# A change to a kernel

A Trainium2 kernel in raw Bass. Each change is traced through the code before it is run; then its result is given, and at the end why.

## The inputs

From the reference program:

~~~python
D_MODEL = 1024
BATCH = 1
SEQ = 256
DEPTH = 2
HEAD_DIM = 64
ATT_WIDTH = D_MODEL // 2
ATT_HEADS = ATT_WIDTH // HEAD_DIM
SG_WIDTH = D_MODEL // 4
SG_GROUPS = 4
SG_GROUP_DIM = SG_WIDTH // SG_GROUPS
CONV_WIDTH = D_MODEL // 4
MIX_WIDTH = ATT_WIDTH + SG_WIDTH + CONV_WIDTH
Q_OFF = 0
K_OFF = Q_OFF + ATT_WIDTH
V_OFF = K_OFF + ATT_WIDTH
SGU_OFF = V_OFF + ATT_WIDTH
SGV_OFF = SGU_OFF + SG_WIDTH
CA_OFF = SGV_OFF + SG_WIDTH
CG_OFF = CA_OFF + CONV_WIDTH
IN_COLS = CG_OFF + CONV_WIDTH
MOBA_BLOCK = 256
MOBA_TOPK = 3
Q_CHUNK = 128
SG_CHUNK = 128
CONV_TAPS = 31
ROPE_THETA = 10000.0
N_EXPERTS = 16
N_EXPERT_GROUPS = 4
EXPERTS_PER_GROUP = N_EXPERTS // N_EXPERT_GROUPS
TOP_K = 2
D_EXPERT = D_MODEL // 2
LN_EPS = 1e-5
NEG = -1e30
DEEPNORM_ALPHA = (2.0 * DEPTH) ** 0.25
DEEPNORM_BETA = (8.0 * DEPTH) ** -0.25
kernel_name = "hymba_moba_gmlp_conformer_grouped_moe"
_drawn_inputs = setup_inputs
def setup_inputs(seed: int = 0) -> dict:
    key = jax.random.key(seed)
    ks = jax.random.split(key, 24)
    f32 = jnp.float32
    nrm = lambda k, shape, sc: jax.random.normal(k, shape, f32) * sc
    gain = lambda k, shape: 1.0 + 0.02 * jax.random.normal(k, shape, f32)
    return {
        "x": jax.random.normal(ks[0], (BATCH, SEQ, D_MODEL), f32),
        "ln_in_g": gain(ks[1], (D_MODEL,)),
        "ln_in_b": nrm(ks[2], (D_MODEL,), 0.02),
        "w_in": nrm(ks[3], (DEPTH, D_MODEL, IN_COLS), D_MODEL ** -0.5),
        "w_out": nrm(ks[4], (DEPTH, MIX_WIDTH, D_MODEL), MIX_WIDTH ** -0.5 * DEEPNORM_BETA),
        "sg_ln_g": gain(ks[5], (DEPTH, SG_WIDTH)),
        "sg_ln_b": nrm(ks[6], (DEPTH, SG_WIDTH), 0.02),
        "sg_w": nrm(ks[7], (DEPTH, SG_GROUPS, SG_CHUNK, SG_CHUNK), SG_CHUNK ** -0.5),
        "sg_b": gain(ks[8], (DEPTH, SG_GROUPS, SG_CHUNK)),
        "conv_w": nrm(ks[9], (DEPTH, CONV_TAPS, CONV_WIDTH), CONV_TAPS ** -0.5),
        "conv_b": nrm(ks[10], (DEPTH, CONV_WIDTH), 0.02),
        "conv_ln_g": gain(ks[11], (DEPTH, CONV_WIDTH)),
        "conv_ln_b": nrm(ks[12], (DEPTH, CONV_WIDTH), 0.02),
        "ln_mix_g": gain(ks[13], (DEPTH, D_MODEL)),
        "ln_mix_b": nrm(ks[14], (DEPTH, D_MODEL), 0.02),
        "w_router": nrm(ks[15], (D_MODEL, N_EXPERTS), D_MODEL ** -0.5),
        "router_bias": nrm(ks[16], (N_EXPERTS,), 0.01),
        "w_gate": nrm(ks[17], (DEPTH, N_EXPERTS, D_MODEL, D_EXPERT), D_MODEL ** -0.5),
        "w_up": nrm(ks[18], (DEPTH, N_EXPERTS, D_MODEL, D_EXPERT), D_MODEL ** -0.5),
        "w_down": nrm(ks[19], (DEPTH, N_EXPERTS, D_EXPERT, D_MODEL), D_EXPERT ** -0.5 * DEEPNORM_BETA),
        "ln_ffn_g": gain(ks[20], (DEPTH, D_MODEL)),
        "ln_ffn_b": nrm(ks[21], (DEPTH, D_MODEL), 0.02),
    }
def setup_inputs(seed=0):
    import zlib
    import numpy as np
    out = dict(_drawn_inputs(seed))
    spreads = {}
    factors = {'sg_ln_g': 14.596,
     'sg_ln_b': 17.202,
     'sg_b': 4.627,
     'conv_b': 3.012,
     'conv_ln_g': 4.413,
     'conv_ln_b': 8.0}
    for name, (base, spread) in spreads.items():
        noise = np.random.default_rng([zlib.crc32(name.encode()), seed]).standard_normal(out[name].shape)
        drawn = base * np.exp(spread * noise) if base else spread * noise
        out[name] = __import__('jax').numpy.asarray(drawn.astype(out[name].dtype))
    for name, factor in factors.items():
        out[name] = (out[name] * factor).astype(out[name].dtype)
    return out
~~~

## The kernel

This version passes the check below. Parts that the changes do not touch are left out, as marked.

~~~python
import math
from contextlib import ExitStack
import numpy as np
import concourse.bass as bass
from concourse import mybir
ALU = mybir.AluOpType
ACT = mybir.ActivationFunctionType
AX_X = mybir.AxisListType.X
AX_XY = mybir.AxisListType.XY
F32 = mybir.dt.float32
BF16 = mybir.dt.bfloat16
I32 = mybir.dt.int32
F32R = mybir.dt.float32r
P = 128
SEQ = 256
TB = SEQ // P
D = 1024
KC = D // P
DEPTH = 2
HD = 64
HEADS = 8
ATT = HEADS * HD
SG = 256
GROUPS = 4
CV = 256
CB = CV // P
TAPS = 31
PAD = TAPS - 1
EXPERTS = 16
EGROUPS = 4
PER_GROUP = EXPERTS // EGROUPS
DE = 512
FC = DE // P
PAIRS = EXPERTS // 2
SLOTS = 64
ROUNDS = SEQ // SLOTS
EPS = 1e-5
NEG = -1e30
ALPHA = (2.0 * DEPTH) ** 0.25
SCALE = HD ** -0.5
BANK = 512
STRIP = 32
UNIT = 4096
RING = 9
MORE_RING = 8
SLABS = 5 + 2
PAIR_UNITS = 6
LAYER_UNITS = SLABS + PAIR_UNITS * PAIRS
SLAB_COLS = [2048, 0, 512, 1536, 1024]
GROUP = 4
TURNS = GROUP * PAIR_UNITS // MORE_RING
ITERS = PAIRS // GROUP
assert GROUP * PAIR_UNITS % MORE_RING == 0
KEEP_START, KEEP_ROUTER, KEEP_SLOTS, KEEP_TURN = 14, 18, 6, 12
GATHER_BANKS = (0, 1, 4, 6)
COMB_BANKS, LAST_COMB_BANKS = (7, 4, 7, 4), (7, 4, 2, 3)
TURNED = 4 * TB
TR_ACT, TR_DVE = TURNED + 3, TURNED + 1
T_WRT = 0
T_COS = T_WRT + KC * STRIP
T_SIN, T_IOTA, T_TIE, T_ID, T_FOLD = T_COS + 64, T_COS + 128, T_COS + 192, T_COS + 208, T_COS + 336
COL_NORMS = 2 * DEPTH
T_COL = T_FOLD + EXPERTS
T_TAPS = T_COL + COL_NORMS * 2 * KC
T_SGB = T_TAPS + CB * (DEPTH * TAPS + DEPTH)
T_BIAS = T_SGB + DEPTH * GROUPS
T_COLS = T_BIAS + EXPERTS
ROUTER_COLS = DEPTH * KC * STRIP
OUT_CHUNKS = [4, 5, 6, 7, 0, 1, 2, 3]
SPLITS = 6
SPLITS_AHEAD = 3
IN_AHEAD = (9, 15)
V_SPLIT = (KC // 2, KC)
IN_CHUNKS = tuple(3 * KC + v for v in V_SPLIT)
IN_DONE = (0, IN_CHUNKS[0], sum(IN_CHUNKS))
LN_TILES = 4 * TB
# ... lines 77 to 90 left out
    cols = t[:, T_COL:T_TAPS].reshape(P, COL_NORMS, 2, KC)
# ... lines 92 to 103 left out
def order_table():
    r = np.arange(P)
    t = np.zeros((P, 3 * P), np.float32)
    t[:, 0:P] = r[:, None] < r[None, :]
    t[:, 2 * P:3 * P] = np.where(r[None, :] > r[:, None], np.float32(NEG), np.float32(0))
    return t
# ... lines 110 to 125 left out
def trunk(nc, x, units, small_cols, order_cols, ln_rows, branch_rows, sgw_cols, out):
    with ExitStack() as ctx:
        def sb(name, shape, dt=F32):
            return ctx.enter_context(nc.sbuf_tensor(name, [P] + shape, dt))
        def sem(name):
            return ctx.enter_context(nc.semaphore(name))
        bank = [ctx.enter_context(nc.psum_tensor(f"bank{i}", [P, BANK], F32)) for i in range(8)]
# ... lines 133 to 186 left out
        slot = sb("slot", [TB, EXPERTS])
# ... lines 188 to 203 left out
        orders = area_b[:, 0:3 * P]
# ... lines 205 to 229 left out
        xe = nc.alloc_sbuf_tensor_at("xe", [P, KC, GROUP * P], F32, offset=xT_at)
        pick = nc.alloc_sbuf_tensor_at("pick", [P, TB, GROUP * P], F32R, offset=area_a_at + 8192)
        back = nc.alloc_sbuf_tensor_at("back", [P, TB, P], F32R, offset=area_b_at + 1024)
        n_hi = nc.alloc_sbuf_tensor_at("n_hi", [P, TB, D], F32R, offset=uv_at)
        n_lo = nc.alloc_sbuf_tensor_at("n_lo", [P, TB, D], F32R, offset=uv_at + 4 * TB * D)
# ... lines 235 to 237 left out
        iota = loaded[:, T_IOTA:T_IOTA + SLOTS]
# ... lines 239 to 313 left out
        class Pass:
            def __init__(self, name, used_sem, landed_sems, unit0, used0, pair0, rounds):
                self.ring = RING if name == "main" else MORE_RING
                self.unit0 = unit0
                self.load0 = unit0
                self.used0 = used0
                self.pair0 = pair0
                self.main = name == "main"
                self.rounds = rounds
                self.used = used_sem
                self.landed = landed_sems
        def moe_sems(name):
            return {k: sem(f"{name}_{k}") for k in (
                "pick", "pick_w", "gathered", "xe", "pick_t", "back", "slot_gate", "silu", "hid", "hid_t", "hidT",
                "gate_done", "y_hi", "y_lo", "comb", "added", "stats")}
        main_sems = moe_sems("moe")
        passes = []
        for l in range(DEPTH):
            m = Pass("main", used, landed, l * LAYER_UNITS + SLABS, l * LAYER_UNITS + SLABS, l * PAIRS, 1)
            m.s = main_sems
            more_used = sem(f"more{l}_used")
            more_landed = [sem(f"more{l}_landed{i}") for i in range(MORE_RING)]
            o = Pass("more", more_used, more_landed, 0, MORE_RING, 0, ROUNDS - 1)
            o.s = moe_sems(f"more{l}")
            o.s["renumber"] = sem(f"more{l}_renumber")
            passes.append((m, o))
        def unit_at(n):
            return ring[:, n % RING, :]
        def wait_unit(pe, n):
            pe.wait_ge(landed[n % RING], 16 * (n // RING + 1))
        def bcast_row(ap1d, n):
            return ap1d.rearrange("(a n) -> a n", a=1).to_broadcast([P, n])
        block = ctx.enter_context(nc.Block())
        @block.sync
        def _(sp):
# ... lines 349 to 351 left out
            def load_slab(l, i, n):
                if n >= RING:
                    sp.wait_ge(used, n - RING + 1)
                src = units[l, i]
                if n == 0:
                    sp.dma_start(unit_at(n)[:, 0:UNIT // 2], src[:, 0:UNIT // 2]).then_inc(first_half_in, 16)
                    sp.dma_start(unit_at(n)[:, UNIT // 2:], src[:, UNIT // 2:]).then_inc(landed[0], 16)
                else:
                    sp.dma_start(unit_at(n), src).then_inc(landed[n % RING], 16)
            def load_pairs(l, ps, pairs, rnd, it):
                for j in range(pairs):
                    for u in range(PAIR_UNITS):
# ... lines 364 to 372 left out
                        else:
                            src = units[l, bass.ds(it * (GROUP * PAIR_UNITS) + (SLABS + k), 1)].rearrange("o p n -> p (o n)")
                        sp.dma_start(ring[:, at, :], src).then_inc(ps.landed[at], 16)
            for l in range(DEPTH):
                main, more = passes[l]
# ... lines 378 to 387 left out
                with sp.If(n > SLOTS):
                    sp.wait_ge(used, (l + 1) * LAYER_UNITS)
                    sp.sem_inc(more.used, MORE_RING)
                    with sp.Fori(0, ROUNDS - 1) as rnd:
                        with sp.Fori(0, ITERS) as it:
                            load_pairs(l, more, GROUP, rnd, it)
                    sp.wait_ge(more.used, MORE_RING + (ROUNDS - 1) * PAIRS * PAIR_UNITS)
            sp.wait_ge(result_ready, 1)
            sp.dma_start(out[0, 0:P, :], h[:, 0, :]).then_inc(out_done, 16)
# ... lines 397 to 402 left out
        def _(pe):
            def keep_clock(at, n):
                for _ in range(n):
                    pe.matmul(bank[at][:, :], ones_bf[:, :], ones_bf[:, :].unsqueeze(1).to_broadcast([P, 4, P]),
                              start=True, stop=True)
            def turn(src, b):
                for half in range(2):
                    dst = bank[2 * b + half]
                    for c in range(4):
                        mm = pe.transpose(dst[:, c * P:(c + 1) * P], src[:, b, (4 * half + c) * P:(4 * half + c + 1) * P], ident)
                    mm.then_inc(tr_pe, 1)
            def sum_strips():
                for n in range(DEPTH):
                    for c in range(KC):
                        q = c % 4 * STRIP
                        mm = pe.matmul(bank[5][q:q + STRIP, 2 * n:2 * n + 2], w_rt[:, c, :], col_par[:, 2 * n + 1, :, c],
                                       start=c < 4, stop=c >= 4)
                mm.then_inc(shift_pe, 1)
            def sum_rows():
                pe.wait_ge(shift_copied, 1)
                for n in range(DEPTH):
                    for i in range(2):
                        at = (2 * n + i) * EXPERTS
                        mm = pe.matmul(bank[7][:, at:at + EXPERTS], strip_sums[:, n, i:i + 1].to_broadcast([P, P]), fold,
                                       start=True, stop=True)
                mm.then_inc(shift_pe, 1)
            def wait_xT(l, b):
                pe.wait_ge(tr_act, TR_ACT * l + TURNED + 2 + b)
                if b == TB - 1:
                    pe.wait_ge(tr_dve, TR_DVE * (l + 1))
# ... lines 433 to 446 left out
            def in_product(l, i, b):
# ... lines 448 to 454 left out
                else:
# ... lines 456 to 462 left out
                    for k, (x, w) in enumerate(((xi_hi[l], w_hi), (xi_lo[l], w_hi), (xi_hi[l], w_lo))):
                        mm = pe.matmul(dst[:, :], x[:, c, b * P:(b + 1) * P], w,
                                       start=c == 0 and k == 0, stop=c == KC - 1 and k == 2)
                        if b == TB - 1 and k == 1:
                            mm.then_inc(in_chunk_used, 1)
                if last:
                    mm.then_inc(used, 1)
                return mm
            def experts(l, ps, pairs, rnd, it):
                s = ps.s
                pairs_before = rnd * PAIRS + it * GROUP
                groups_before = rnd * ITERS + it
                def nth(name, j, k=1, per=1):
                    pe.wait_ge(s[name], pairs_before * per + ((ps.pair0 + j) * per + k))
                def nth_group(name, g, k, per):
                    pe.wait_ge(s[name], groups_before * per + ((ps.pair0 // GROUP + g) * per + k))
                def landed_unit(k):
                    at = (ps.unit0 + k) % ps.ring
                    turns = rnd * (ITERS * TURNS * 16) + it * (TURNS * 16)
                    pe.wait_ge(ps.landed[at], turns + 16 * ((ps.load0 + k) // ps.ring + 1))
                    return ring[:, at, :]
                def first_gather(part):
                    for b in range(TB):
                        nth_group("pick", 0, b + 1, TB)
                        pe.wait_ge(n_hi_ready if part is n_hi else n_lo_ready, TB * l + b + 1)
                        for c in range(4):
                            mm = pe.matmul(bank[GATHER_BANKS[c]][:, :], part[:, b, c * P:(c + 1) * P], pick[:, b, :],
                                           start=b == 0 and part is n_hi, stop=b == TB - 1 and part is n_lo)
                            if b == TB - 1 and part is n_lo:
                                mm.then_inc(s["gathered"], 1)
                def gather(g, chunks):
                    for c in chunks:
                        if c >= 2:
                            nth_group("xe", g, c - 1, KC)
                        elif c == 0 and g:
                            nth("back", GROUP * g - 1)
                            nth("slot_gate", GROUP * g - 1)
                        for b in range(TB):
                            if c == 0:
                                nth_group("pick", g, b + 1, TB)
                            for part in (n_hi, n_lo):
                                mm = pe.matmul(bank[c % 2][:, :], part[:, b, c * P:(c + 1) * P], pick[:, b, :],
                                               start=b == 0 and part is n_hi, stop=b == TB - 1 and part is n_lo)
                        mm.then_inc(s["gathered"], 1)
                def turn_pick(j):
                    nth("pick_w", j)
                    for b in range(TB):
                        mm = pe.transpose(bank[j % 2][:, b * P:(b + 1) * P], pick_w[:, b, :], ident)
                    mm.then_inc(s["pick_t"], 1)
                def gate_up(j):
                    g, at = j // GROUP, (j % GROUP) * P
                    for u in range(4):
                        if ps.main and j == 0:
                            if u in (1, 2):
                                gather(0, (2 * u + 2, 2 * u + 3))
                        elif j % GROUP == 0 and u == 2:
                            gather(g, range(4, KC))
                        w = landed_unit(PAIR_UNITS * j + u).rearrange("p (c m e n) -> p c m e n", c=2, m=2, e=2)
                        for c, m in (((0, 0), (0, 1), (1, 0), (1, 1)) if u < 3 else ((0, 0), (1, 0), (0, 1), (1, 1))):
                            k = 2 * u + c
                            if j % GROUP == 0 and m == 0:
                                nth_group("xe", g, k + 1, KC)
                            for e in range(2):
                                mm = pe.matmul(bank[2 + m][e * SLOTS:(e + 1) * SLOTS, :],
                                               xe[:, k, at + e * SLOTS:at + (e + 1) * SLOTS], w[:, c, m, e, :],
                                               start=k == 0, stop=k == KC - 1)
                            if k == KC - 1 and m == 0:
                                mm.then_inc(s["gate_done"], 1)
                        mm.then_inc(ps.used, 1)
                def turn_hid(j):
                    nth("hid", j)
                    for c in range(FC):
                        mm = pe.transpose(bank[2][:, c * P:(c + 1) * P], hid[:, c * P:(c + 1) * P], ident)
                    mm.then_inc(s["hid_t"], 1)
                def down(j):
                    nth("hidT", j)
                    for n in range(2):
                        w = landed_unit(PAIR_UNITS * j + 4 + n).rearrange("p (k e n) -> p k e n", k=FC, e=2)
                        for k in range(FC):
                            if ps.main and j == pairs - 1 and n == 1 and k == 2:
                                combine(j, (0, 1))
                            for e in range(2):
                                mm = pe.matmul(bank[5 + n][e * SLOTS:(e + 1) * SLOTS, :], hidT[:, k, e * SLOTS:(e + 1) * SLOTS],
                                               w[:, k, e, :], start=k == 0, stop=k == FC - 1)
                        mm.then_inc(ps.used, 1)
                def added(j, k):
                    nth("added", j, k - (2 * l if ps.main else 0), 4)
                def add_rows(j):
                    added(j - 1, 4)
                    for b in range(TB):
                        pe.matmul(bank[LAST_COMB_BANKS[2 + b]][:, :], ident, acc[:, b, BANK:D], start=True, stop=False)
                def combine(j, parts):
                    for k in parts:
                        n, b = k // 2, k % 2
                        if k == 0:
                            nth("back", j)
                        if b == 0:
                            nth("y_lo", j, n + 1, 2)
                        banks = LAST_COMB_BANKS if ps.main and j == pairs - 1 else COMB_BANKS
                        if banks[k] == COMB_BANKS[k] and k >= 2:
                            added(j, k - 1)
                        elif k < 2 and j:
                            added(j - 1, k + 3)
                        rows_in_bank = ps.main and j == pairs - 1 and n == 1
                        for part in (y_hi, y_lo):
                            mm = pe.matmul(bank[banks[k]][:, :], back[:, b, :], part[:, n * BANK:(n + 1) * BANK],
                                           start=part is y_hi and not rows_in_bank, stop=part is y_lo)
                        mm.then_inc(s["comb"], 1)
                fullest_here = None
                if ps.main:
                    first_gather(n_hi)
                    first_gather(n_lo)
                else:
                    gather(0, range(0, 4))
                for j in range(pairs):
                    if ps.main and j == pairs - 1:
                        pe.wait_ge(routed, l + 1)
                        fullest_here = pe.value_load(fullest[0:1, l:l + 1], min_val=0, max_val=SEQ)
                    gate_up(j)
                    if j == 0:
                        turn_pick(0)
                        turn_hid(0)
                    else:
                        combine(j - 1, (0, 1))
                        turn_hid(j)
                        combine(j - 1, (2, 3))
                        turn_pick(j)
                    down(j)
                    if (j + 1) % GROUP == 0 and j + 1 < pairs:
                        gather((j + 1) // GROUP, range(0, 4))
                if ps.main:
                    add_rows(pairs - 1)
                    combine(pairs - 1, (2, 3))
                else:
                    combine(pairs - 1, range(4))
                return fullest_here
            def more_rounds(l):
                with pe.Fori(0, ROUNDS - 1) as rnd:
                    with pe.Fori(0, ITERS) as it:
                        experts(l, passes[l][1], GROUP, rnd, it)
            def layer(l):
# ... lines 604 to 730 left out
                for b in range(TB):
                    pe.wait_ge(strips_copied, TB * l + b + 1)
                    pe.matmul(bank[(5, 4)[b]][:, 64:64 + EXPERTS], part_logits[:, b, :], fold,
                              start=True, stop=True).then_inc(router_pe, 1)
                keep_clock(2, KEEP_ROUTER)
                pe.wait_ge(mask_ready, l + 1)
# ... lines 737 to 765 left out
        def _(act):
            def load_ln_rows(i):
                act.dma_start(ln_par[:, :, :].rearrange("p i n -> p (i n)"), bcast_row(ln_rows[i], 2 * D)).then_inc(par_in, 16)
            def scaled_columns(stage, norm, parts):
                for b, half in parts:
                    act.wait_ge(tr_pe, 4 * stage + 2 * b + half + 1)
                    for i in range(4):
                        c = 4 * half + i
                        act.activation(xT[:, c, b * P:(b + 1) * P], bank[2 * b + half][:, i * P:(i + 1) * P],
                                       ACT.Identity, scale=col_par[:, norm, 0, c:c + 1],
                                       bias=col_par[:, norm, 1, c:c + 1]).then_inc(tr_act, 1)
            def in_x_high(l):
                for b in range(TB):
                    act.wait_ge(tr_dve, TR_DVE * l + 4 * (b + 1))
                    act.wait_ge(tr_act, TR_ACT * l + 4 * (b + 1))
                    act.activation(xi_hi[l][:, :, b * P:(b + 1) * P], xT[:, :, b * P:(b + 1) * P], ACT.Copy)\
                       .then_inc(xi_hi_ready, 1)
# ... lines 783 to 793 left out
            def w_high(l, i):
                n = l * LAYER_UNITS + 5 + i // KC
                if i % KC == 0:
                    act.wait_ge(landed[n % RING], 16 * (n // RING + 1))
                if i >= SPLITS:
                    act.wait_ge(chunk_used, 2 * KC * l + i - SPLITS + 1)
                c = OUT_CHUNKS[i % KC]
                act.activation(w_split[i % SPLITS][:, 0, :], unit_at(n)[:, c * BANK:(c + 1) * BANK], ACT.Copy)\
                   .then_inc(w_hi_ready, 1)
            def half_turned(l, b, half):
                act.wait_ge(tr_pe, 4 * (3 * l + 2) + 2 * b + half + 1)
                act.activation(xT[:, 4 * half:4 * half + 4, b * P:(b + 1) * P],
                               bank[2 * b + half][:, :].rearrange("p (c t) -> p c t", c=4), ACT.Copy).then_inc(tr_act, 1)
            def strips_out(l, b):
                act.wait_ge(strips_pe, TB * l + b + 1)
                act.activation(part_logits[:, b, :], bank[4 + 2 * b][:, 0:P], ACT.Copy).then_inc(strips_copied, 1)
            def x_high(l):
                for half in range(2):
                    for b in range(TB):
                        act.wait_ge(tr_pe, 4 * (3 * l + 1) + TB * half + b + 1)
                        act.activation(x_hi[:, 4 * half:4 * half + 4, b * P:(b + 1) * P],
                                       bank[(5 + 2 * b, b)[half]][:, :].rearrange("p (c t) -> p c t", c=4), ACT.Copy)\
                           .then_inc(x_hi_ready, 1)
            def normal_high(l, b):
                act.wait_ge(norm_ready, 2 * TB * l + TB + b + 1)
                act.activation(n_hi[:, b, :], normal[:, b, :], ACT.Copy).then_inc(n_hi_ready, 1)
            def experts(l, ps, pairs, rnd, it):
                s = ps.s
                pairs_before = rnd * PAIRS + it * GROUP
                groups_before = rnd * ITERS + it
                units_before = pairs_before * PAIR_UNITS
                def nth(name, j, k=1, per=1):
                    act.wait_ge(s[name], pairs_before * per + ((ps.pair0 + j) * per + k))
                def tokens(g):
                    for c in range(KC):
                        act.wait_ge(s["gathered"], groups_before * KC + ((ps.pair0 // GROUP + g) * KC + c + 1))
                        at = GATHER_BANKS[c] if ps.main and g == 0 and c < 4 else c % 2
                        act.activation(xe[:, c, :], bank[at][:, :], ACT.Identity,
                                       scale=col_par[:, 2 * l + 1, 0, c:c + 1], bias=col_par[:, 2 * l + 1, 1, c:c + 1])\
                           .then_inc(s["xe"], 1)
                for j in range(pairs):
                    if j % GROUP == 0:
                        tokens(j // GROUP)
                    nth("gate_done", j)
                    act.activation(silu, bank[2][:, :], ACT.Silu).then_inc(s["silu"], 1)
                    nth("pick_t", j)
                    act.activation(unread, bank[j % 2][:, 0:SEQ], ACT.Copy, accum_out=slot_gate[:, j % 2:j % 2 + 1])\
                       .then_inc(s["slot_gate"], 1)
                    nth("slot_gate", j)
                    if ps.main and j == 0:
                        act.wait_ge(h_ready, 2 * TB * (l + 1))
                    for n in range(2):
                        act.wait_ge(ps.used, units_before + (ps.used0 + PAIR_UNITS * j + 5 + n))
                        act.activation(y_hi[:, n * BANK:(n + 1) * BANK], bank[5 + n][:, :], ACT.Copy,
                                       scale=slot_gate[:, j % 2:j % 2 + 1]).then_inc(s["y_hi"], 1)
            act.preload_act_table(ACT.Identity)
            act.wait_ge(table_in, 16)
            act.wait_ge(shift_pe, 1)
# ... lines 852 to 934 left out
            def inverse_deviations(n):
                for _ in range(n):
                    i = norms[0]
                    norms[0] += 1
                    pool.wait_ge(ln_var, i + 1)
                    pool.tensor_tensor(rstd[:, i:i + 1], var_eps[:, i:i + 1], half_neg[:, :], ALU.pow)\
                        .then_inc(ln_rstd, 1)
# ... lines 942 to 946 left out
            def gain_and_shift(b, first):
                pool.wait_ge(norm_ready, first + b + 1)
                pool.wait_ge(par_in, 16 * (first // TB + 1))
                pool.tensor_tensor(h[:, b, :], normal[:, b, :], ln_par[:, 0, :], ALU.mult).then_inc(gain_step, 1)
                products[0] += 1
                pool.wait_ge(gain_step, products[0])
                pool.tensor_tensor(h[:, b, :], h[:, b, :], ln_par[:, 1, :], ALU.add).then_inc(h_ready, 1)
            def router_weights(n):
                pool.tensor_tensor(w_rt_gain[:, n, :, :], w_rt,
                                   col_par[:, 2 * n + 1, 0, :].unsqueeze(2).to_broadcast([P, KC, STRIP]),
                                   ALU.mult).then_inc(w_rt_scaled, 1)
            def in_w_low(l, i):
                pool.wait_ge(in_hi_ready, IN_DONE[l] + i + 1)
                at, cols = (l * LAYER_UNITS + 1 + i // KC) % RING, slice(i % KC * BANK, (i % KC + 1) * BANK)
                pool.tensor_tensor(in_lo[at][:, cols], ring[:, at, cols], in_hi[i][:, :].bitcast(F32),
                                  ALU.subtract).then_inc(in_lo_ready, 1)
            def rotate(l, i):
                for b in range(TB):
                    pool.wait_ge(rot_products, 2 * TB * l + 2 * i + b + 1)
                    a = by_cos[b].rearrange("p (h x d) -> p h x d", h=HEADS, x=2)
                    s = by_sin[b].rearrange("p (h x d) -> p h x d", h=HEADS, x=2)
                    o = qk_rows[:, b, i * ATT:(i + 1) * ATT].rearrange("p (h x d) -> p h x d", h=HEADS, x=2)
                    pool.tensor_tensor(o[:, :, 0, :], a[:, :, 0, :], s[:, :, 1, :], ALU.subtract)
                    pool.tensor_tensor(o[:, :, 1, :], a[:, :, 1, :], s[:, :, 0, :], ALU.add).then_inc(rot_done, 1)
# ... lines 971 to 999 left out
        def _(dve):
            steps = [0]
            def mark(ins):
                steps[0] += 1
                ins.then_inc(dve_step, 1)
                return steps[0]
            def step(ins):
                dve.wait_ge(dve_step, mark(ins))
            norms = [0]
            def norm_stats(src, b, width):
                parts = max(1, width // BANK)
                w = width // parts
                for k in range(parts):
                    ins = dve.bn_stats(stats[:, b, k, :], src[:, k * w:(k + 1) * w])
                step(ins)
                return norm_variance(b, parts)
            def norm_variance(b, parts):
                i = norms[0]
                norms[0] += 1
                step(dve.bn_aggr(mv[:, b, :], stats[:, b, 0:parts, :]))
                dve.tensor_scalar(var_eps[:, i:i + 1], mv[:, b, 1:2], EPS, None, ALU.add).then_inc(ln_var, 1)
                return i
            def norm_apply(i, src, dst, b, gain, shift, signal):
                step(dve.scalar_tensor_tensor(out=dst, in0=src, scalar=mv[:, b, 0:1], in1=gain,
                                              op0=ALU.subtract, op1=ALU.mult))
                dve.wait_ge(ln_rstd, i + 1)
                dve.scalar_tensor_tensor(out=dst, in0=dst, scalar=rstd[:, i:i + 1], in1=shift,
                                         op0=ALU.mult, op1=ALU.add).then_inc(signal, 1)
            def norm_center(i, src, b):
                dve.wait_ge(ln_rstd, i + 1)
                dve.tensor_scalar(normal[:, b, :], src, mv[:, b, 0:1], rstd[:, i:i + 1], ALU.subtract, ALU.mult)\
                   .then_inc(norm_ready, 1)
            def layer_norms(src, dst, gain, shift, width, signal):
                i = [norm_stats(src(b), b, width) for b in range(TB)]
                for b in range(TB):
                    norm_apply(i[b], src(b), dst(b), b, gain, shift, signal)
            def half_turned(l, b):
                dve.wait_ge(tr_pe, 4 * (3 * l + 2) + 2 * b + 2)
                dve.tensor_copy(xT[:, 4:8, b * P:(b + 1) * P], bank[2 * b + 1][:, :].rearrange("p (c t) -> p c t", c=4))\
                   .then_inc(tr_dve, 1)
            def scaled_columns(stage, norm):
                for b in range(TB):
                    dve.wait_ge(tr_pe, 4 * stage + 2 * b + 2)
                    for c in range(4):
                        dve.tensor_scalar(xT[:, 4 + c, b * P:(b + 1) * P], bank[2 * b + 1][:, c * P:(c + 1) * P],
                                          col_par[:, norm, 0, 4 + c:5 + c], col_par[:, norm, 1, 4 + c:5 + c],
                                          ALU.mult, ALU.add).then_inc(tr_dve, 1)
            def in_x_low(l):
                for b in range(TB):
                    dve.wait_ge(xi_hi_ready, TB * l + b + 1)
                    for half in range(2):
                        x = slice(4 * half, 4 * half + 4), slice(b * P, (b + 1) * P)
                        ins = dve.tensor_tensor(xi_lo[l][:, x[0], x[1]], xT[:, x[0], x[1]],
                                                xi_hi[l][:, x[0], x[1]].bitcast(F32), ALU.subtract)
                    ins.then_inc(xi_lo_ready, 1)
            def w_low(l, i):
                dve.wait_ge(w_hi_ready, 2 * KC * l + i + 1)
                w, c = w_split[i % SPLITS], OUT_CHUNKS[i % KC]
                dve.tensor_tensor(w[:, 1, :], unit_at(l * LAYER_UNITS + 5 + i // KC)[:, c * BANK:(c + 1) * BANK],
                                  w[:, 0, :].bitcast(F32), ALU.subtract).then_inc(w_lo_ready, 1)
# ... lines 1060 to 1068 left out
            def over_sums(l, qb, h0, h1):
                dve.wait_ge(exp_done, 2 * HEADS * l + HEADS * qb + h1)
                step(dve.reciprocal(row_inv[:, qb, h0:h1], row_sum[:, qb, h0:h1]))
                e = (prob0, prob1)[qb][:, h0:h1, :]
                dve.tensor_tensor(e, e, row_inv[:, qb, h0:h1].unsqueeze(2).to_broadcast([P, h1 - h0, (qb + 1) * P]),
                                  ALU.mult).then_inc(prob_ready, 1)
            def residual(l, b, n):
                half = h[:, b, n * BANK:(n + 1) * BANK]
                dve.scalar_tensor_tensor(out=half, in0=half, scalar=ALPHA, in1=bank[4 + 2 * b + n][:, :],
                                         op0=ALU.mult, op1=ALU.add).then_inc(residual_ready, 1)
                dve.wait_ge(residual_ready, 2 * TB * l + TB * n + b + 1)
                return dve.bn_stats(stats[:, b, n, :], half)
            def keep_means():
                step(dve.tensor_copy(in_mean[:, :, :], mv[:, :, 0:1]))
            def layer_input(l, b, norm):
                dve.wait_ge(par_in, 16 * (2 * l + 1))
                step(dve.scalar_tensor_tensor(out=h[:, b, :], in0=h[:, b, :], scalar=in_mean[:, b, :], in1=ln_par[:, 0, :],
                                              op0=ALU.subtract, op1=ALU.mult))
                dve.scalar_tensor_tensor(out=h[:, b, :], in0=h[:, b, :], scalar=rstd[:, norm[b]:norm[b] + 1],
                                         in1=ln_par[:, 1, :], op0=ALU.mult, op1=ALU.add).then_inc(h_ready, 1)
                dve.wait_ge(h_ready, 2 * TB * l + b + 1)
# ... lines 1090 to 1105 left out
                def against(v, n):
                    v = v.rearrange("p (g j) -> p g j", j=4)
                    them = v.unsqueeze(2).to_broadcast([P, n, 4, 4])
                    one = v.unsqueeze(3).to_broadcast([P, n, 4, 4])
                    over, equal = (cmp[:, i, 0:16 * n].rearrange("p (g i j) -> p g i j", i=4, j=4) for i in range(2))
                    dve.tensor_tensor(over, them, one, ALU.is_gt)
                    return dve.tensor_tensor(equal, them, one, ALU.is_equal)
                def earlier(n):
                    equal = cmp[:, 1, 0:16 * n].rearrange("p (g i j) -> p g i j", i=4, j=4)
                    return dve.tensor_tensor(equal, equal, tie.unsqueeze(1).to_broadcast([P, n, 4, 4]), ALU.mult)
                def rank_sum(dst, n):
                    return dve.tensor_reduce(dst, cmp[:, :, 0:16 * n].rearrange("p i (x j) -> p x i j", j=4), AX_XY, ALU.add)
# ... lines 1118 to 1146 left out
            def gates(l):
                ra = rank[:, :, :].rearrange("p b e -> p (b e)")
                dve.tensor_reduce(fullest[:, l:l + 1], bank[5][:, 32:48], AX_X, ALU.max).then_inc(routed, 1)
                step(dve.tensor_tensor(ra, mask_row[:, :, :].rearrange("p b e -> p (b e)"),
                                       score[:, :, :].rearrange("p b e -> p (b e)"), ALU.mult))
                step(dve.tensor_reduce(wsum[:, 0, :], rank[:, :, :], AX_X, ALU.add))
                step(dve.reciprocal(wsum[:, 1, :], wsum[:, 0, :]))
                for b in range(TB):
                    ins = dve.tensor_scalar(gate[:, b, :], rank[:, b, :], wsum[:, 1, b:b + 1], None, ALU.mult)
                step(ins)
                dve.wait_ge(routed, l + 1)
            def router_scores(l, b, i):
                z = rt_e[:, b, :]
                dve.wait_ge(router_pe, TB * l + b + 1)
                step(dve.scalar_tensor_tensor(out=z, in0=router_rows[:, l, 0, :], scalar=mv[:, b, 0:1],
                                              in1=bank[(5, 4)[b]][:, 64:64 + EXPERTS],
                                              op0=ALU.mult, op1=ALU.subtract))
                dve.scalar_tensor_tensor(out=z, in0=z, scalar=rstd[:, i:i + 1], in1=router_rows[:, l, 1, :],
                                         op0=ALU.mult, op1=ALU.subtract).then_inc(score_in, 1)
            def normal_low(l, b):
                dve.wait_ge(n_hi_ready, TB * l + b + 1)
                dve.tensor_tensor(n_lo[:, b, :], normal[:, b, :], n_hi[:, b, :].bitcast(F32), ALU.subtract)\
                   .then_inc(n_lo_ready, 1)
            def experts(l, ps, pairs, rnd, it):
                s = ps.s
                pairs_before = rnd * PAIRS + it * GROUP
                groups_before = rnd * ITERS + it
                units_before = pairs_before * PAIR_UNITS
                def nth(name, j, k=1, per=1):
                    dve.wait_ge(s[name], pairs_before * per + ((ps.pair0 + j) * per + k))
                def picks(g):
                    if ps.rounds > 1:
                        dve.wait_ge(s["renumber"], rnd + 1)
                    for b in range(TB):
                        nums = slot[:, b, bass.ds(it * (2 * GROUP) + 2 * GROUP * g, 2 * GROUP)]
                        dve.tensor_tensor(pick[:, b, :].rearrange("p (e s) -> p e s", s=SLOTS),
                                          iota.unsqueeze(1).to_broadcast([P, 2 * GROUP, SLOTS]),
                                          nums.unsqueeze(2).to_broadcast([P, 2 * GROUP, SLOTS]), ALU.is_equal)\
                           .then_inc(s["pick"], 1)
                def weighted_picks(j):
                    g, at = j // GROUP, (j % GROUP) * P
                    dve.wait_ge(s["pick"], groups_before * TB + ((ps.pair0 // GROUP + g) * TB + TB))
                    wts = gate[:, :, bass.ds(it * (2 * GROUP) + 2 * j, 2)]
                    dve.tensor_tensor(pick_w.rearrange("p b (e s) -> p b e s", e=2),
                                      pick[:, :, at:at + P].bitcast(F32).rearrange("p b (e s) -> p b e s", e=2),
                                      wts.unsqueeze(3).to_broadcast([P, TB, 2, SLOTS]), ALU.mult).then_inc(s["pick_w"], 1)
                def add_back(j, parts):
                    for k in parts:
                        n, b = k // 2, k % 2
                        nth("comb", j, k + 1, 4)
                        a = acc[:, b, n * BANK:(n + 1) * BANK]
                        dve.tensor_tensor(a, a, bank[COMB_BANKS[k]][:, :], ALU.add).then_inc(s["added"], 1)
                def sum_stats(j, parts):
                    for k in parts:
                        n, b = k // 2, k % 2
                        nth("added", j, k + 1 - (2 * l if ps.main else 0), 4)
                        dve.bn_stats(stats[:, b, n, :], acc[:, b, n * BANK:(n + 1) * BANK]).then_inc(s["stats"], 1)
                picks(0)
                if ps.main:
                    normal_low(l, 0)
                    normal_low(l, 1)
                    gates(l)
                weighted_picks(0)
                fullest_here = dve.value_load(fullest[0:1, l:l + 1], min_val=0, max_val=SEQ) if ps.main else None
                for j in range(pairs):
                    nth("silu", j)
                    dve.wait_ge(ps.used, units_before + (ps.used0 + PAIR_UNITS * j + 4))
                    dve.tensor_tensor(hid, silu, bank[3][:, :], ALU.mult).then_inc(s["hid"], 1)
                    if ps.main and j == 1:
                        dve.wait_ge(acc_init, TB * (l + 1))
                    if j:
# ... lines 1218 to 1242 left out
                else:
                    for parts in ((0, 1), (2, 3)):
                        add_back(pairs - 1, parts)
                        sum_stats(pairs - 1, parts)
                    dve.wait_ge(s["stats"], 4 * (rnd * ITERS + it + 1))
                return fullest_here
            x_norm = []
# ... lines 1250 to 1256 left out
            for l in range(DEPTH):
# ... lines 1258 to 1347 left out
                with dve.If(n > SLOTS):
                    dve.wait_ge(rows_kept, TB * (l + 1))
                    with dve.Fori(0, ROUNDS - 1) as rnd:
                        dve.tensor_scalar(slot[:, :, :], slot[:, :, :], -float(SLOTS), None, ALU.add)\
                           .then_inc(more.s["renumber"], 1)
                        with dve.Fori(0, ITERS) as it:
                            experts(l, more, GROUP, rnd, it)
# ... lines 1355 to 1385 left out
def kernel(**inputs):
# ... lines 1387 to 1390 left out
    for name, a in layouts(**{name: np.asarray(a) for name, a in inputs.items()}).items():
        a = np.ascontiguousarray(a)
        arrays[f"in_{name}"] = a
        args.append(nc.dram_tensor(f"in_{name}", a.shape, mybir.dt.from_np(a.dtype), kind="ExternalInput").ap())
    args.append(nc.dram_tensor("out_0", (1, SEQ, D), F32, kind="ExternalOutput").ap())
# ... lines 1396 to 1399 left out
~~~

## The check

Each version is built for the chip and then run in the instruction-level simulator with its race detector on. The run must end, and the outputs must be finite and agree with the reference within bounds. A version can fail by a data race, a semaphore race, a deadlock, NaN or inf, wrong values, a read of memory that it has not written, or a refusal by the build. The simulator fills memory that was never written with NaN and refuses most reads of bytes that still belong to an earlier tile. The race detector takes semaphore waits and drains, with what follows from them, as order. Queue order serves between TensorE's matmuls and transposes, except in the row-tile case below; on another engine it does not order a compute instruction's write after an earlier compute instruction's read, whatever the distance. It also counts as data races, when nothing orders them, two engines on one PSUM bank and 32-partition quadrant, reads included; two matmuls from different row tiles of one tiling mode into one bank and quadrant; and two Pool instructions in which different Q7 cores both read or both write the same 16 partitions, the cores being counted from each operand's start partition. A wait on an engine's compute instruction covers its earlier compute instructions. Most reads of SBUF or PSUM bytes last written under another tensor's name are refused, padding included.

## Change 1, to the kernel above

~~~diff
--- before.py
+++ after.py
@@ -52,7 +52,9 @@
 ITERS = PAIRS // GROUP
 assert GROUP * PAIR_UNITS % MORE_RING == 0
 KEEP_START, KEEP_ROUTER, KEEP_SLOTS, KEEP_TURN = 14, 18, 6, 12
-GATHER_BANKS = (0, 1, 4, 6)
+FIRST_BANKS = (0, 1)
+REST_BANKS = (1, 4, 7, 6)
+GATHERS = {"main": (3 * KC, 3 * TB), "more": (KC, TB)}
 COMB_BANKS, LAST_COMB_BANKS = (7, 4, 7, 4), (7, 4, 2, 3)
 TURNED = 4 * TB
 TR_ACT, TR_DVE = TURNED + 3, TURNED + 1
@@ -322,6 +324,7 @@
                 self.rounds = rounds
                 self.used = used_sem
                 self.landed = landed_sems
+                self.chunks, self.picks = GATHERS[name]
         def moe_sems(name):
             return {k: sem(f"{name}_{k}") for k in (
                 "pick", "pick_w", "gathered", "xe", "pick_t", "back", "slot_gate", "silu", "hid", "hid_t", "hidT",
@@ -474,32 +477,48 @@
                 groups_before = rnd * ITERS + it
                 def nth(name, j, k=1, per=1):
                     pe.wait_ge(s[name], pairs_before * per + ((ps.pair0 + j) * per + k))
-                def nth_group(name, g, k, per):
-                    pe.wait_ge(s[name], groups_before * per + ((ps.pair0 // GROUP + g) * per + k))
+                def before(g, per, parts):
+                    return groups_before * per + (l * per + (g + 1) * parts if ps.main else g * parts)
+                def wait_pick(g, b):
+                    pe.wait_ge(s["pick"], before(g, ps.picks, TB) + (b + 1))
+                def wait_xe(g, k):
+                    pe.wait_ge(s["xe"], before(g, ps.chunks, KC) + k)
                 def landed_unit(k):
                     at = (ps.unit0 + k) % ps.ring
                     turns = rnd * (ITERS * TURNS * 16) + it * (TURNS * 16)
                     pe.wait_ge(ps.landed[at], turns + 16 * ((ps.load0 + k) // ps.ring + 1))
                     return ring[:, at, :]
-                def first_gather(part):
+                def first_pair(part):
                     for b in range(TB):
-                        nth_group("pick", 0, b + 1, TB)
+                        pe.wait_ge(s["pick"], l * ps.picks + (b + 1))
                         pe.wait_ge(n_hi_ready if part is n_hi else n_lo_ready, TB * l + b + 1)
-                        for c in range(4):
-                            mm = pe.matmul(bank[GATHER_BANKS[c]][:, :], part[:, b, c * P:(c + 1) * P], pick[:, b, :],
-                                           start=b == 0 and part is n_hi, stop=b == TB - 1 and part is n_lo)
+                        for c in range(KC):
+                            mm = pe.matmul(bank[FIRST_BANKS[c // 4]][:, c % 4 * P:(c % 4 + 1) * P], part[:, b, c * P:(c + 1) * P],
+                                           pick[:, b, 0:P], start=b == 0 and part is n_hi, stop=b == TB - 1 and part is n_lo,
+                                           skip_group_check=True)
                             if b == TB - 1 and part is n_lo:
                                 mm.then_inc(s["gathered"], 1)
+                def other_pairs(chunks):
+                    for c in chunks:
+                        if c >= 4:
+                            wait_xe(0, c - 3)
+                        for b in range(TB):
+                            if c == 0:
+                                wait_pick(0, b)
+                            for part in (n_hi, n_lo):
+                                mm = pe.matmul(bank[REST_BANKS[c % 4]][:, 0:3 * P], part[:, b, c * P:(c + 1) * P], pick[:, b, P:],
+                                               start=b == 0 and part is n_hi, stop=b == TB - 1 and part is n_lo)
+                        mm.then_inc(s["gathered"], 1)
                 def gather(g, chunks):
                     for c in chunks:
                         if c >= 2:
-                            nth_group("xe", g, c - 1, KC)
+                            wait_xe(g, c - 1)
                         elif c == 0 and g:
                             nth("back", GROUP * g - 1)
                             nth("slot_gate", GROUP * g - 1)
                         for b in range(TB):
                             if c == 0:
-                                nth_group("pick", g, b + 1, TB)
+                                wait_pick(g, b)
                             for part in (n_hi, n_lo):
                                 mm = pe.matmul(bank[c % 2][:, :], part[:, b, c * P:(c + 1) * P], pick[:, b, :],
                                                start=b == 0 and part is n_hi, stop=b == TB - 1 and part is n_lo)
@@ -512,16 +531,17 @@
                 def gate_up(j):
                     g, at = j // GROUP, (j % GROUP) * P
                     for u in range(4):
-                        if ps.main and j == 0:
-                            if u in (1, 2):
-                                gather(0, (2 * u + 2, 2 * u + 3))
-                        elif j % GROUP == 0 and u == 2:
+                        if j % GROUP == 0 and u == 2 and not (ps.main and j == 0):
                             gather(g, range(4, KC))
                         w = landed_unit(PAIR_UNITS * j + u).rearrange("p (c m e n) -> p c m e n", c=2, m=2, e=2)
                         for c, m in (((0, 0), (0, 1), (1, 0), (1, 1)) if u < 3 else ((0, 0), (1, 0), (0, 1), (1, 1))):
                             k = 2 * u + c
-                            if j % GROUP == 0 and m == 0:
-                                nth_group("xe", g, k + 1, KC)
+                            if ps.main and j == 0 and m == 0:
+                                pe.wait_ge(s["xe"], l * ps.chunks + k + 1)
+                            elif ps.main and j == 1 and m == 0:
+                                wait_xe(0, k + 1)
+                            elif j % GROUP == 0 and m == 0:
+                                wait_xe(g, k + 1)
                             for e in range(2):
                                 mm = pe.matmul(bank[2 + m][e * SLOTS:(e + 1) * SLOTS, :],
                                                xe[:, k, at + e * SLOTS:at + (e + 1) * SLOTS], w[:, c, m, e, :],
@@ -536,6 +556,8 @@
                     mm.then_inc(s["hid_t"], 1)
                 def down(j):
                     nth("hidT", j)
+                    if ps.main and j == 0:
+                        wait_xe(0, KC)
                     for n in range(2):
                         w = landed_unit(PAIR_UNITS * j + 4 + n).rearrange("p (k e n) -> p k e n", k=FC, e=2)
                         for k in range(FC):
@@ -570,8 +592,8 @@
                         mm.then_inc(s["comb"], 1)
                 fullest_here = None
                 if ps.main:
-                    first_gather(n_hi)
-                    first_gather(n_lo)
+                    first_pair(n_hi)
+                    first_pair(n_lo)
                 else:
                     gather(0, range(0, 4))
                 for j in range(pairs):
@@ -579,7 +601,12 @@
                         pe.wait_ge(routed, l + 1)
                         fullest_here = pe.value_load(fullest[0:1, l:l + 1], min_val=0, max_val=SEQ)
                     gate_up(j)
-                    if j == 0:
+                    if j == 0 and ps.main:
+                        other_pairs(range(0, 4))
+                        turn_pick(0)
+                        turn_hid(0)
+                        other_pairs(range(4, KC))
+                    elif j == 0:
                         turn_pick(0)
                         turn_hid(0)
                     else:
@@ -824,21 +851,32 @@
                 units_before = pairs_before * PAIR_UNITS
                 def nth(name, j, k=1, per=1):
                     act.wait_ge(s[name], pairs_before * per + ((ps.pair0 + j) * per + k))
-                def tokens(g):
-                    for c in range(KC):
-                        act.wait_ge(s["gathered"], groups_before * KC + ((ps.pair0 // GROUP + g) * KC + c + 1))
-                        at = GATHER_BANKS[c] if ps.main and g == 0 and c < 4 else c % 2
-                        act.activation(xe[:, c, :], bank[at][:, :], ACT.Identity,
+                def tokens(g, chunks, cols):
+                    at = slice(0, P) if cols == P else slice(P, GROUP * P) if cols < GROUP * P else slice(0, GROUP * P)
+                    for c in chunks:
+                        done = (l * ps.chunks + (0 if cols == P else (g + 1) * KC) if ps.main else g * KC)
+                        act.wait_ge(s["gathered"], groups_before * ps.chunks + (done + c + 1))
+                        if cols == P:
+                            src = bank[FIRST_BANKS[c // 4]][:, c % 4 * P:(c % 4 + 1) * P]
+                        elif cols < GROUP * P:
+                            src = bank[REST_BANKS[c % 4]][:, 0:cols]
+                        else:
+                            src = bank[c % 2][:, :]
+                        act.activation(xe[:, c, at], src, ACT.Identity,
                                        scale=col_par[:, 2 * l + 1, 0, c:c + 1], bias=col_par[:, 2 * l + 1, 1, c:c + 1])\
                            .then_inc(s["xe"], 1)
                 for j in range(pairs):
                     if j % GROUP == 0:
-                        tokens(j // GROUP)
+                        tokens(j // GROUP, range(KC), P if ps.main and j == 0 else GROUP * P)
                     nth("gate_done", j)
                     act.activation(silu, bank[2][:, :], ACT.Silu).then_inc(s["silu"], 1)
+                    if ps.main and j == 0:
+                        tokens(0, range(4), 3 * P)
                     nth("pick_t", j)
                     act.activation(unread, bank[j % 2][:, 0:SEQ], ACT.Copy, accum_out=slot_gate[:, j % 2:j % 2 + 1])\
                        .then_inc(s["slot_gate"], 1)
+                    if ps.main and j == 0:
+                        tokens(0, range(4, KC), 3 * P)
                     nth("slot_gate", j)
                     if ps.main and j == 0:
                         act.wait_ge(h_ready, 2 * TB * (l + 1))
@@ -1174,18 +1212,20 @@
                 units_before = pairs_before * PAIR_UNITS
                 def nth(name, j, k=1, per=1):
                     dve.wait_ge(s[name], pairs_before * per + ((ps.pair0 + j) * per + k))
-                def picks(g):
+                def picks(g, e0=0, e1=2 * GROUP):
                     if ps.rounds > 1:
                         dve.wait_ge(s["renumber"], rnd + 1)
+                    n = e1 - e0
                     for b in range(TB):
-                        nums = slot[:, b, bass.ds(it * (2 * GROUP) + 2 * GROUP * g, 2 * GROUP)]
-                        dve.tensor_tensor(pick[:, b, :].rearrange("p (e s) -> p e s", s=SLOTS),
-                                          iota.unsqueeze(1).to_broadcast([P, 2 * GROUP, SLOTS]),
-                                          nums.unsqueeze(2).to_broadcast([P, 2 * GROUP, SLOTS]), ALU.is_equal)\
+                        nums = slot[:, b, bass.ds(it * (2 * GROUP) + 2 * GROUP * g + e0, n)]
+                        dve.tensor_tensor(pick[:, b, e0 * SLOTS:e1 * SLOTS].rearrange("p (e s) -> p e s", s=SLOTS),
+                                          iota.unsqueeze(1).to_broadcast([P, n, SLOTS]),
+                                          nums.unsqueeze(2).to_broadcast([P, n, SLOTS]), ALU.is_equal)\
                            .then_inc(s["pick"], 1)
                 def weighted_picks(j):
                     g, at = j // GROUP, (j % GROUP) * P
-                    dve.wait_ge(s["pick"], groups_before * TB + ((ps.pair0 // GROUP + g) * TB + TB))
+                    made = l * ps.picks + (TB if j == 0 else (g + 2) * TB) if ps.main else (g + 1) * TB
+                    dve.wait_ge(s["pick"], groups_before * ps.picks + made)
                     wts = gate[:, :, bass.ds(it * (2 * GROUP) + 2 * j, 2)]
                     dve.tensor_tensor(pick_w.rearrange("p b (e s) -> p b e s", e=2),
                                       pick[:, :, at:at + P].bitcast(F32).rearrange("p b (e s) -> p b e s", e=2),
@@ -1201,11 +1241,14 @@
                         n, b = k // 2, k % 2
                         nth("added", j, k + 1 - (2 * l if ps.main else 0), 4)
                         dve.bn_stats(stats[:, b, n, :], acc[:, b, n * BANK:(n + 1) * BANK]).then_inc(s["stats"], 1)
-                picks(0)
                 if ps.main:
+                    picks(0, 0, 2)
                     normal_low(l, 0)
                     normal_low(l, 1)
+                    picks(0, 2)
                     gates(l)
+                else:
+                    picks(0)
                 weighted_picks(0)
                 fullest_here = dve.value_load(fullest[0:1, l:l + 1], min_val=0, max_val=SEQ) if ps.main else None
                 for j in range(pairs):
~~~

### Trace

1. Hunks in order.
 - Constants: `GATHER_BANKS` goes; `FIRST_BANKS=(0,1)`, `REST_BANKS=(1,4,7,6)` and `GATHERS` (main 24 chunks and 6 picks a layer, more 8 and 2) arrive.
 - Pass: `self.chunks, self.picks`.
 - TensorE waits: `nth_group` becomes `before`, `wait_pick`, `wait_xe`.
 - TensorE gathers: `first_pair` (pick columns 0:128, eight chunks packed four to a bank in banks 0 and 1) and `other_pairs` (columns 128:512, banks 1, 4, 7, 6).
 - `gate_up`: the interleaved gathers for pair 0 go; new `xe` waits for pairs 0 and 1.
 - `down`: `wait_xe(0, KC)` for pair 0.
 - Body: `first_pair` twice; `other_pairs` around `turn_pick(0)` and `turn_hid(0)`.
 - ScalarE: `tokens(g, chunks, cols)`, split in three calls for group 0.
 - VectorE: `picks` over expert ranges, new `pick` counts, `picks(0,0,2)` then `picks(0,2)`.

2. `gathered` counts, main. `first_pair` increments only in `b == TB - 1 and part is n_lo`: 8. `other_pairs` adds 8 and `gather(1,...)` adds 8, which is 24 a layer, as `GATHERS` says. ScalarE waits `l*24 + c + 1` for the first call, `l*24 + 8 + c + 1` for the second and third, and `l*24 + 16 + c + 1` for g=1. For l=1 the first wait is 25 and the last is 48. They agree.

3. `xe` counts. ScalarE increments 8, then 4+4, then 8. TensorE waits `l*24 + k + 1` at j=0, `l*24 + 8 + k` through `wait_xe(0, k)`, and `l*24 + 16 + k` for g=1. In the more pass `before` gives `groups_before*8 + g*8` with g=0, equal to the old value since `pair0` is 0. Settled for both passes.

4. `pick` counts. VectorE increments 2, 2 and, for group 1, 2. `wait_pick(0,b)` waits `6l+2+b+1`, `wait_pick(1,b)` waits `6l+4+b+1`. `weighted_picks(0)` waits `6l+2`, j=1..3 wait `6l+4`, j=4..7 wait `6l+6`. The call of `picks(1)` and its guard against TensorE's reads are in lines left out, so nothing is concluded there.

5. Can the new order deadlock? TensorE: `first_pair` needs picks 1,2, `n_hi_ready` and `n_lo_ready`; VectorE makes the picks and `n_lo_ready` before `picks(0,2)`, and ScalarE makes `n_hi_ready` in `normal_high`. `gate_up(0)` needs eight `xe` from ScalarE's first call, which needs only the eight gathers. `other_pairs(range(0,4))` needs picks 3,4, made before `gates(l)`. `turn_pick(0)` needs `pick_w`, and `turn_hid(0)` needs `hid`, which needs `silu`, issued by ScalarE before its second `tokens`. `other_pairs(range(4,KC))` waits `xe` 9..12 of the layer, which the second `tokens` gives. ScalarE's third call needs gathers 13..16, which come before `down(0)`. No cycle in the printed lines.

6. Bank reuse. Does `other_pairs` c=0 overwrite bank 1 while ScalarE reads chunks 4..7 there? `gate_up(0)` at u=3, c=1, m=0 waits for eight `xe`, all earlier on TensorE; it is closed. `turn_pick(0)` writes bank 0, freed by the same wait. In `other_pairs`, c=4..7 reuse banks 1, 4, 7, 6 and `wait_xe(0, c - 3)` covers chunk c-4. `down(0)` writes banks 5 and 6; bank 6 was read for chunks 3 and 7, and `wait_xe(0, KC)` closes that. The same wait frees bank 1 for `turn_pick(1)` and banks 7 and 4 for `combine(0, ...)`. Bank 7 as a gather bank is new: the residual's VectorE read of it precedes the picks on VectorE, whose later semaphore TensorE awaits. Other earlier users may be in left-out parts of `layer` and `routing`; unknown.

7. `xe` columns. ScalarE's second call writes 128:512 and TensorE reads 0:128 in `gate_up(0)`: disjoint. Pair 1 reads 128:256 behind `wait_xe(0, k + 1)`. `pick` halves are likewise disjoint: `picks(0,2)` writes 128:512 while `first_pair` reads 0:128. Shapes: eight chunks × 128 columns fill two banks of 512 fp32; 384 columns fit a bank; `src` and `xe[:, c, at]` are 128, 384 or 512 wide on both sides. ScalarE may read PSUM and write SBUF.

8. Question on `first_pair`: are the four accumulation groups per bank open together? The loop is b outside, c inside, and `first_pair(n_hi)` runs whole before `first_pair(n_lo)`. Each chunk has `start=b == 0 and part is n_hi`. Trip b=0, n_hi, bank 0:
 - c=0, start: bits of bank 0 cleared over four quadrants, columns 0:128 written and set.
 - c=1, start: clears the whole bank's bits again, columns 0:128 included; sets 128:256.
 - c=2, then c=3: the same. At the end only columns 384:512 have bits set; the data of c=0..2 remains with bits clear.
 This is the zero region in the Trainium skill's "PSUM — Partial Sum Buffer": a first matmul clears the 2 KiB bank on each quadrant written, not just its columns.

9. Trip b=1, n_hi, start False. c=0: bits clear, so the result overwrites the b=0 product instead of adding; bits set. c=1 and c=2 likewise; c=3 adds. Bank 1 does the same: c=4,5,6 overwrite and c=7 adds. The n_lo trips then add to all. So in chunks 0,1,2,4,5,6 the high part of tokens 0..127 is gone.

10. Could another line rescue this? No memset of banks 0 and 1 with start False throughout occurs; `skip_group_check=True` changes no flag and only asks that the group check be left out. The former `first_gather` gave each chunk its own bank, so its four open groups never shared a zero region. `sum_strips` puts c=0..3 in separate quadrants and finishes n=0 before n=1 starts, so it gives no precedent.

11. Size of the damage. A slot of expert 0 or 1 that picks a token of block 0 receives the b=1 product, 0 for that slot, plus its n_lo residue. After gain and shift `xe` is nearly the shift alone in six of eight 128-row chunks. Those experts' outputs for block-0 tokens are then computed from a quarter of the input, and gates weight them by order one. All numbers stay finite: overwritten data is a real product and nothing unwritten is read. With 256 tokens, top 2 of 16, some 16 tokens per expert in block 0 are hit, in both layers.

12. `other_pairs` for comparison: one chunk per bank, its four matmuls consecutive, start only on the first. Correct.

13. Weighing: counts, order and bank handovers hold in the printed lines. The certain fault is the clearing of neighbours' bits in `first_pair`, on every schedule, with finite but wrong token inputs for experts 0 and 1. A race through a left-out guard is only possible. The forecast is wrong values.

Verdict before the run: it gives wrong values (chance of passing: 8 in 100).

### Result

The version failed with a data race.

~~~text
PsumBankConflict: PSUM bank conflict (core 0): Activation READ(bank0) and the earlier PE WRITE(bank0) both use PSUM bank 0, partitions 0-31, and nothing orders them: the earlier instruction is PE instruction #547 and engine Activation is only synchronized with PE instructions through #544.
Prior Instruction I-1616 :  PE Matmult out=[dt.float32@bank0_set+384:[[512, 128], [1, 128]]] in=[dt.float32r@pick_99_set+512:[[1024, 128], [1, 128]], dt.float32r@n_lo_102_set+1408:[[2048, 128], [1, 128]]] start_tensor_calc=False stop_tensor_calc=True tile_size=(128, 128) tile_position=(0, 0)  update:S[moe_gathered]++1
Current Instruction I-6778 : ACT Activation wait:S[moe_gathered]>=1 out=[dt.float32@xe_98_set:[[4096, 128], [1, 128]]] in=[dt.float32@bank0_set:[[512, 128], [1, 128]], dt.float32@small_set+888:[[1080, 128], [1, 1]], dt.float32@small_set+880:[[1080, 128], [1, 1]], 0] func=ActivationFunctionType.Identity  update:S[moe_xe]++1
~~~

## Trying a fix

The message sets ScalarE's read of `bank0` columns 0:128 against PE #547, the n_lo, b=1 product of c=3 at `bank0`+384. Four chunks now share a bank, but `tokens` waits `done + c + 1`, here 1, which covers PE only through #544, the product of c=0. Products c=1, 2 and 3 may still write that bank. Packing by `FIRST_BANKS[c // 4]` set it off. A repair can wait for the last chunk of the bank: 4 for c=0..3, 8 for c=4..7. Raising the count in `tokens` does this and keeps every increment and the packing. The start flag of `first_pair` is a second slip, found in steps 8 and 9: only c=0 and c=4 may clear their banks.

~~~diff
--- before.py
+++ after.py
@@ -495,5 +495,5 @@
                         for c in range(KC):
                             mm = pe.matmul(bank[FIRST_BANKS[c // 4]][:, c % 4 * P:(c % 4 + 1) * P], part[:, b, c * P:(c + 1) * P],
-                                           pick[:, b, 0:P], start=b == 0 and part is n_hi, stop=b == TB - 1 and part is n_lo,
+                                           pick[:, b, 0:P], start=b == 0 and part is n_hi and c % 4 == 0, stop=b == TB - 1 and part is n_lo,
                                            skip_group_check=True)
                             if b == TB - 1 and part is n_lo:
@@ -856,5 +856,5 @@
                     for c in chunks:
                         done = (l * ps.chunks + (0 if cols == P else (g + 1) * KC) if ps.main else g * KC)
-                        act.wait_ge(s["gathered"], groups_before * ps.chunks + (done + c + 1))
+                        act.wait_ge(s["gathered"], groups_before * ps.chunks + (done + (c // 4 * 4 + 4 if cols == P else c + 1)))
                         if cols == P:
                             src = bank[FIRST_BANKS[c // 4]][:, c % 4 * P:(c % 4 + 1) * P]
~~~

The first call waits for 4 or 8 gathers of its layer, all issued before TensorE needs any `xe`, so no cycle arises, and no write to the bank stays open. One clear per bank lets c=1..3 and 5..7 overwrite at b=0 and add afterwards. Totals stay 24 and 6. The remaining risk is a left-out guard of `picks(1)` or an earlier reader of bank 7 that the first race hid; later waits likely cover both. Chance of passing: 77 in 100.

The patched version passed the check.

The passing run bears out both changes together: one clear per bank and a wait for the bank's last chunk. Neither hunk was run alone, so the start flag rests on the zero region rule, and the patched version was not run on a chip. The patch cures the race. It gives up only the overlap of ScalarE's reads with TensorE's remaining products in the same bank. The packing stays.

## Why change 1 failed

The deciding rule is the check's: two engines on one PSUM bank and 32-partition quadrant with nothing to order them are a race, even at disjoint columns. The Trainium skill's "PSUM — Partial Sum Buffer" says a chip raises `PSUM_COLLISION` for such overlap, and colliding reads mostly return wrong data. A chip would be harmed whenever the two accesses overlap in time. Before the change, `GATHER_BANKS` gave each of the four chunks of `first_gather` its own bank, so count c+1 also marked the last write to it.

The trace in hindsight. Step 2 closed with "They agree" after matching the counts of `gathered`. Its counts hold, but it did not ask what TensorE still writes to that bank after count c+1. Step 6 examined reuse of banks by `other_pairs` and later users, never ScalarE's first read against the rest of `first_pair`. Step 13's "bank handovers hold in the printed lines" is therefore false, and so is its "A race through a left-out guard is only possible" as the whole account of races: this race lies in printed lines. Step 10 noted the separate banks of `first_gather`, but used them only for the accumulation bits. Setting `mm.then_inc(s["gathered"], 1)` inside the c loop beside `c // 4` shows the race.

The fault of steps 8 and 9 stands by the skill's zero region rule, though no run showed its wrong values: the race is what the check reported. The patched version lacks it, since `start` now also needs `c % 4 == 0`; the other three chunks of each bank find clear bits, overwrite once and then add.

To carry over. When a change packs several matmul outputs into one PSUM bank on the same quadrants, check that the reader's wait covers every write there that is not ordered after the read, not only the write of its own columns. Where several accumulation groups are open there at once, check that only the first matmul issued has start set, or that the region is zeroed first and none has it.
